# A change to a kernel

A Trainium2 kernel in raw Bass. Each change is traced through the code before it is run; then its result is given, and at the end why.

## The inputs

From the reference program:

~~~python
D_MODEL = 1024
BATCH = 1
SEQ = 256
DEPTH = 2
HEAD_DIM = 64
N_HEADS = D_MODEL // HEAD_DIM
N_KV_HEADS = 4
GROUP = N_HEADS // N_KV_HEADS
ROPE_THETA = 10000.0
RMS_EPS = 1e-6
NEG_INF = -1e30
POS_INF = 1e30
IDX_HEADS = 8
IDX_DIM = HEAD_DIM
DSA_TOPK = 256
DSA_Q_BLOCK = 128
CMP_LEN = 32
CMP_STRIDE = 16
CMP_HIDDEN = 256
SLC_LEN = 64
SLC_TOPN = 16
WINDOW = 512
NSA_Q_BLOCK = 64
N_NSA_BRANCH = 3
D_FF = 256 * ((8 * D_MODEL // 3 + 255) // 256)
N_EXPERTS = 8
TOP_K_EXPERTS = 2
D_FF_EXPERT = 7 * D_MODEL // 2
N_A_LAYERS = max(1, DEPTH // 2)
N_B_LAYERS = DEPTH - N_A_LAYERS
N_DENSE_LAYERS = (DEPTH + 1) // 2
N_MOE_LAYERS = DEPTH // 2
A_WIDTHS = (N_HEADS * HEAD_DIM, N_KV_HEADS * HEAD_DIM, N_KV_HEADS * HEAD_DIM, IDX_HEADS * IDX_DIM, IDX_DIM, IDX_HEADS)
A_IN = sum(A_WIDTHS)
B_IN = N_HEADS * HEAD_DIM + N_NSA_BRANCH * N_HEADS
KV_WIDTH = 2 * N_NSA_BRANCH * N_KV_HEADS * HEAD_DIM
F32 = jnp.float32
DEPTH_2 = 1
GRID_W = 64
CTX_LEN = 256
D_MIX = D_MODEL
def setup_inputs(seed=0):
    out = dict(first_inputs(seed))
    for name, value in second_inputs(seed + 1).items():
        if name != "x":
            out[name + "_2"] = value
    return out
def setup_inputs(seed=0):
    import zlib
    import numpy as np
    out = dict(_drawn_inputs(seed))
    spreads = {}
    factors = {'kv_gain': 3.488,
     'b_kv_ada': 8.0,
     'g_post_ffn_2': 4.748,
     'conv_b_2': 8.0,
     'mlstm_skip_2': 3.585,
     'b_router_group_2': 2.72,
     'b_router_expert_2': 8.0}
    for name, (base, spread) in spreads.items():
        noise = np.random.default_rng([zlib.crc32(name.encode()), seed]).standard_normal(out[name].shape)
        drawn = base * np.exp(spread * noise) if base else spread * noise
        out[name] = jnp.asarray(drawn.astype(out[name].dtype))
    for name, factor in factors.items():
        out[name] = (out[name] * factor).astype(out[name].dtype)
    return out
~~~

## The kernel

This version passes the check below. Parts that the changes do not touch are left out, as marked.

~~~python
import math
from contextlib import ExitStack
import numpy as np
import concourse.bass as bass
from concourse import mybir
F32 = mybir.dt.float32
I32 = mybir.dt.int32
ACT = mybir.ActivationFunctionType
ALU = mybir.AluOpType
AX = mybir.AxisListType.X
P = 128
D = 1024
KT = D // P
T = 256
NT = T // P
HD = 64
# ... lines 17 to 20 left out
NCMP = 15
D_FF = 2816
E1 = 8
F1 = 3584
E2 = 16
F2 = 512
# ... lines 27 to 32 left out
TAKEN = -3e38
SCALE = HD ** -0.5
NSLOT = 6
# ... lines 36 to 42 stand in the diff
    ("inv", 1), ("rank", E2), ("bwd", 1),
    ("before", P), ("iota", 96), ("part", 1), ("part64", 1),
    ("attn_gain", 2 * KT), ("ffn_gain", 2 * KT), ("kv_gain", KT), ("final_gain", KT),
    ("g_pre_mix", KT), ("g_post_mix", KT), ("g_pre_ffn", KT), ("g_post_ffn", KT),
    ("b_ada", 96), ("b_kv_ada", 16), ("b_ada_2", 48), ("c", KT), ("c2", KT * 2),
    ("router", KT * E1), ("router2", KT * 20), ("brouter2", 20), ("pe_k", 16), ("pe_v", 16),
# ... lines 49 to 54 stand in the diff
    for name, w in pack:
        off[name] = (n, w)
        n += w
# ... lines 58 to 60 left out
def program(nc, A, out):
    with ExitStack() as ctx:
        def sb(name, shape, dt=F32):
            return ctx.enter_context(nc.sbuf_tensor(name, shape, dt))
        def sem(name):
            return ctx.enter_context(nc.semaphore(name))
        def b3v(ap):
            return ap.rearrange("p (s n) -> p s n", s=2)
        ring = sb("ring", [P, NSLOT, SLOT])
        pack = sb("pack", [P, NPACK])
        posi = sb("posi", [P, T], I32)
# ... lines 72 to 85 left out
        tmp = sb("tmp", [P, 2, 512])
        cols = sb("cols", [P, 96])
        small = sb("small", [P, 12, 48])
        psum = ctx.enter_context(nc.psum_tensor("psum", [P, 8, 512], F32))
        def pk(name, *dims):
            o, w = OFF[name]
            ap = pack[:, o:o + w]
            if dims:
                ap = ap.rearrange(f"p (a b) -> p a b", a=dims[0])
            return ap
        def ar(o, n):
            return arena[:, o:o + n]
# ... lines 98 to 120 left out
        sg = ar(8192, 1024).rearrange("p (i a n) -> p i a n", i=2, a=2)
        hid = ar(9216, 1024).rearrange("p (i a n) -> p i a n", i=2, a=2)
# ... lines 123 to 146 left out
        flat = uT.rearrange("p a n -> p (a n)")
# ... lines 148 to 160 left out
        land = [sem(f"landed{i}") for i in range(NSLOT)]
        s_acc = sem("columns_weighted"); s_sums = sem("columns_summed")
        s_rsum = sem("row_sums"); s_rcopy = sem("row_sums_taken"); s_row = sem("modulation_row"); s_rowc = sem("modulation_row_taken")
        class Mix:
            def __init__(self, tag, E, F, N, nland, tab, few):
# ... lines 166 to 171 stand in the diff
                self.g, self.sg, self.u = sem(f"{tag}_gates_done"), sem(f"{tag}_silu_done"), sem(f"{tag}_ups_done")
                self.hid, self.dn = sem(f"{tag}_hidden_ready"), sem(f"{tag}_downs_done")
                self.s = sem(f"{tag}_scattered")
                self.yA, self.yV = sem(f"{tag}_rows_low"), sem(f"{tag}_rows_high")
                self.selg, self.v = sem(f"{tag}_scatter_ready"), sem(f"{tag}_vector_steps")
                self.slots = []
                self.land = [sem(f"{tag}_landed{i}") for i in range(nland)]
                self.tab = tab
                flat = uT.rearrange("p a n -> p (a n)")
                self.xg = flat[:, 0:KT * N].rearrange("p (k n) -> p k n", k=KT)
                self.silu = ar(8192, 8 * N).rearrange("p (i n) -> p i n", i=2)
                self.hidden = ar(8960, 8 * N).rearrange("p (i n) -> p i n", i=2)
                self.sums = ar(0, KT * N).rearrange("p (k n) -> p k n", k=KT)
# ... lines 185 to 193 stand in the diff
        vec = sem("vector_steps")
        consts = sem("consts_ready")
        s_cact = sem("c_activated")
# ... lines 197 to 213 left out
        s_a = sem("choices_ready"); s_tab = sem("tables_ready")
# ... lines 215 to 223 left out
        ident = pk("ident")
        stream, turn = [], list(range(NSLOT))
        landed = [0] * NSLOT
        place, freed = {}, {}
# ... lines 228 to 230 left out
        def add(name, src, a, b, rel=None, slot=None):
# ... lines 232 to 263 left out
        def add_ffn_in(c):
            f0, f1 = 512 * c, min(512 * c + 512, D_FF)
            end = -(-f1 // 256)
# ... lines 267 to 299 left out
        mix[0].slots = [next_slot() for _ in range(3)]
        HELD = next_slot()
        for n in range(2):
# ... lines 303 to 314 stand in the diff
            if n >= FIRST:
                freed[nm] = (s_acc, n + 1 - FIRST)
        jobs = []
        taken = {"A": 0, "V": 0}
        took_sem = {"A": act_took, "V": dve_took}
# ... lines 320 to 338 left out
        def bc(ap, a):
            return ap.rearrange("p (a n) -> p a n", a=1).to_broadcast([ap.shape[0], a, ap.shape[1]])
# ... lines 341 to 379 left out
        def _(pe):
            def chunk(name):
                slot, val, a, b = place[name]
                pe.wait_ge(land[slot], val)
# ... lines 384 to 451 left out
            def attention(kind, ks, vs, extra=None):
                units, base = att_units(kind), att_base[kind]
# ... lines 454 to 513 left out
            def ffn(names, half, ntot, X, base, ahead, between):
                def down(h):
                    dchunk = names[h // 2][2]
                    pe.wait_ge(s_hid, half + h + 1)
# ... lines 518 to 531 left out
                for h in range(ntot):
                    if h % 2 == 0:
                        ffn.g = names[h // 2][0]()
                    if half + h >= 2:
                        pe.wait_ge(s_sg, half + h - 1)
# ... lines 537 to 545 left out
                    if half + h >= 2:
                        pe.wait_ge(s_hid, half + h - 1)
# ... lines 548 to 571 left out
            def routing(m, X):
# ... lines 573 to 581 left out
                a, E = small[:, 0:2, 0:M.E], M.E
# ... lines 583 to 586 left out
                pe.matmul(b[:, 2 * E:3 * E], ones[:], a[:, 1, :], start=False, stop=True).then_inc(res, 1)
                settle()
                for bank, o in ((3, 46), (2, 54)):
                    if o == 54:
                        keep_busy(2, 0)
                        pe.wait_ge(s_lg, m + 1)
                    for q in range(4):
                        mm = pe.matmul(psum[:, bank, P * q:P * q + P], cols[:, o + q:o + q + 1].to_broadcast([P, P]), ident,
                                       start=True, stop=True)
                    mm.then_inc(s_gr, 1)
            def gather(M):
                N = M.N
# ... lines 599 to 605 stand in the diff
            def first_mixture():
                M = mix[0]
                N, CH = M.N, M.CH
                wg, wu = (slot_view(M.slots[r], KT, 512) for r in range(2))
                wd = slot_view(M.slots[2], 4, D)
                def block(out, w, x, c0, **kw):
                    for hc in range(2):
# ... lines 613 to 619 left out
                pe.wait_ge(s_tab, 1)
                def tile(q, W):
                    pe.wait_ge(M.xgA, q + 1)
                    pe.wait_ge(M.xgV, q + 1)
# ... lines 624 to 626 left out
                    with pe.Fori(0, CH) as c:
                        n = q * CH + c
                        for k in range(KT):
                            if k % 4 == 0:
                                pe.wait_ge(M.land[k // 4], n * 16 + 16)
# ... lines 632 to 636 left out
                        for k in range(KT):
                            if k % 4 == 0:
                                pe.wait_ge(M.land[2 + k // 4], n * 16 + 16)
# ... lines 640 to 643 left out
                        pe.wait_ge(M.sg, n + 1)
# ... lines 645 to 649 left out
                        for f in range(4):
                            if f in (0, 3):
                                pe.wait_ge(M.hid, n * 2 + (1 if f == 0 else 2))
                            if f % 2 == 0:
                                pe.wait_ge(M.land[4 + f // 2], n * 16 + 16)
# ... lines 655 to 657 left out
                            if f % 2:
                                mm.then_inc(M.dn, 1)
# ... lines 660 to 665 left out
                    mm.then_inc(M.tr, 1)
# ... lines 667 to 675 left out
                last = pe.value_load(M.tab[0:1, TABLE:TABLE + 1], min_val=0, max_val=TABLE - 2)
                wide = pe.value_load(M.tab[0:1, TABLE + 1:TABLE + 2], min_val=1, max_val=TABLE - 2)
                with pe.Fori(0, wide) as q:
                    tile(q, N)
                with pe.Fori(wide, last + 1) as q:
                    tile(q, M.few)
# ... lines 682 to 690 stand in the diff
                            r, j = HD * half, k + KT // 2 * half
                            mm = pe.matmul(psum[:, 4 + j // 2, T * (j % 2):T * (j % 2) + T],
                                           rows_by_slot[r:r + HD, P * k:P * k + P], M.selG[r:r + HD, :], start=False,
                                           stop=False, skip_group_check=True)
                    mm.then_inc(M.s, 1)
                pe.wait_ge(M.sel, 1)
                pe.wait_ge(*mark["byt"][-1])
                gather(M)
# ... lines 699 to 739 stand in the diff
                pe.wait_ge(M.yV, done)
                pe.wait_ge(M.selg, done)
# ... lines 742 to 1018 left out
            def head_scores(j):
                both, one = key_blocks(j)
# ... lines 1021 to 1032 left out
            def head_sums(j):
                both, one = key_blocks(j)
# ... lines 1035 to 1078 left out
            for n in range(2):
                w = chunk(f"out2.{n}")
                for i in range(2):
# ... lines 1082 to 1086 left out
                    for m, (jj, k) in enumerate(steps):
                        if first and k < 4:
                            pe.wait_ge(s_m, k + 1)
                        X = sq[:, k, :] if k < 4 else uf[:, k - 4, :]
                        mm = pe.matmul(b[:, T * jj:T * jj + T], w[:, k, 256 * i + P * jj:256 * i + P * jj + P], X,
                                       start=(m == 0 if first else k == 0), stop=(k == (3 if first else KT - 1)),
                                       skip_group_check=True)
# ... lines 1094 to 1122 left out
        def _(act):
# ... lines 1124 to 1138 left out
            def activate_c():
                act.wait_ge(s_pack, 16)
                co = OFF["c"][0]
                act.activation(cact[:], pack[:, co:co + 3 * KT], ACT.Silu).then_inc(s_cact, 1)
            def h_pairs(v):
                return lambda i: (s_hT, 4 * v - 3 + i)
            def shift(dst, s, signal=None):
# ... lines 1146 to 1149 left out
                if signal is not None:
                    act.wait_ge(s_shift, shift.n)
                    act.sem_inc(signal, 1)
            shift.n = 0
            def raws(r, rows=P, n=2):
# ... lines 1155 to 1160 left out
                act.activation(raw[0:rows, r % 2, 0:n, :], b[0:rows, 0:n, :], ACT.Copy).then_inc(act_took, 1)
# ... lines 1162 to 1168 left out
            def attention(kind):
                units, base, heads = att_units(kind), att_base[kind], {"dsa": 0, "nsa": 4}[kind]
                n = len(units)
                def exponentials(u):
                    L = units[u][3]
                    x = expo[u % 3].rearrange("p (j n) -> p j n", j=4)
                    act.wait_ge(s_scored, base + u + 1)
# ... lines 1176 to 1180 left out
                def turned_copy(u):
                    L = units[u][3]
                    nk, w = -(-L // P), min(P, L)
                    act.wait_ge(s_turn, base + u + 1)
                    act.activation(expoT[u % 2][0:w, 0:4 * P * nk].rearrange("p (a n) -> p a n", a=nk), turned(w, nk),
                                   ACT.Copy).then_inc(s_turned, 1)
                def row_copy(c):
                    r = 32 * (c % 3)
                    act.wait_ge(s_row, c + 1)
                    act.activation(mod_rows[c // 3][r:r + 2, :], psum[r:r + 2, 0, :], ACT.Copy).then_inc(s_rowc, 1)
                def heads_copy(g):
                    act.wait_ge(s_oT, heads + g + 1)
                    act.activation(oT[:, 2 * g:2 * g + 2, :], b3(psum[:, 1 + g, :], 2), ACT.Copy).then_inc(s_otook, 1)
# ... lines 1194 to 1203 left out
            def silu(half, n):
                for h in range(n):
                    act.wait_ge(s_g, half + h + 1)
                    if half + h >= 2:
                        act.wait_ge(s_hid, half + h - 1)
                    act.activation(sg[:, h % 2], b3(psum[:, h % 2, :], 2), ACT.Silu).then_inc(s_sg, 1)
            def top(n):
                act.wait_ge(s_top, n)
                act.activation(small[:, 5:7, 0:1], small[:, 5:7, 0:1], ACT.Exp).then_inc(s_e, 1)
            def routing(m):
# ... lines 1214 to 1222 left out
                for i in range(4):
                    ins = act.activation(b3(psum[:, 4 + i, :], 4), bc(zeros[:], 4), ACT.Copy)
                ins.then_inc(s_zero, 1)
                for i, (bank, dst) in enumerate(((3, wrow), (2, grow))):
# ... lines 1227 to 1233 stand in the diff
            def clear_low():
                act.activation(b3(psum[:, 2, :], 4), bc(zeros[:], 4), ACT.Copy).then_inc(mix[0].clA, 1)
            def first_mixture():
                M = mix[0]
                N, CH = M.N, M.CH
# ... lines 1239 to 1242 left out
                act.wait_ge(s_tab, 1)
                last = act.value_load(M.tab[0:1, TABLE:TABLE + 1], min_val=0, max_val=TABLE - 2)
                with act.Fori(0, last + 1) as q:
                    with act.Fori(0, CH) as c:
                        n = q * CH + c
                        act.wait_ge(M.g, n * 2 + 2)
                        act.activation(M.silu[:, 0, :], psum[:, 0, 0:4 * N], ACT.Silu).then_inc(M.sg, 1)
                    act.wait_ge(M.dn, q * (2 * CH) + 2 * CH)
                    act.activation(M.sums[:, 0:4, :], psum[:, 2, 0:4 * N].rearrange("p (k n) -> p k n", k=4),
                                   ACT.Copy).then_inc(M.ytA, 1)
                    act.wait_ge(M.gath, q + 2)
                    inputs(M)
                    act.wait_ge(M.tr, q + 1)
# ... lines 1256 to 1258 left out
            def second_mixture():
                M = mix[1]
                act.sem_inc(M.yA, 1)
# ... lines 1262 to 1271 stand in the diff
                    by_slot(M)
                return last + 2
            act.dma_start(posi[:], A["positions"][0:1, :].to_broadcast([P, T])).then_inc(s_pos, 16)
            norm(hT, h_pairs(1))
            for p in range(FIRST // 2):
                copy_job("mrow", tmp[:, p, :], lambda b: b)
# ... lines 1278 to 1304 left out
            for q, (r, m) in enumerate(rounds()):
                act.wait_ge(s_rsum, q + 1)
                act.activation(sum_rows[r][0:32 * m, :], psum[0:32 * m, 1 + q % 3, :], ACT.Copy).then_inc(s_rcopy, 1)
# ... lines 1308 to 1316 left out
            for n in range(2):
                b = next_job(act, "w1", "A")
                terms = cols[:, 88 + 2 * n:90 + 2 * n]
                act.activation(terms, b[:, 60:136:75], ACT.Copy).then_inc(s_pe, 1)
# ... lines 1321 to 1347 left out
            for i in range(2):
                act.wait_ge(s_xc, 2 * i + 2)
                act.activation(xm[:, 2 * i:2 * i + 2, 1, 1:1 + T], b3(psum[:, 6 + i, :], 2), ACT.Copy).then_inc(s_xctook, 1)
            for i in range(2):
                copy_job("xm", xm[:, 2 * i:2 * i + 2, 0, 1:1 + T], lambda b: b3(b, 2))
            for i in range(2):
                b = next_job(act, "z", "A")
                act.activation(zs[:, 2 * i:2 * i + 2, :], b3(b, 2), ACT.Silu).then_inc(act_took, 1)
# ... lines 1356 to 1380 left out
            for j in range(8):
                both, one = key_blocks(j)
# ... lines 1383 to 1420 left out
        def _(dve):
            count = {}
            def V(ins, s=None):
                s = s or vec
                count[s] = count.get(s, 0) + 1
                ins.then_inc(s, 1)
                dve.wait_ge(s, count[s])
# ... lines 1428 to 1430 left out
            tt, ts, stt = dve.tensor_tensor, dve.tensor_scalar, dve.scalar_tensor_tensor
# ... lines 1432 to 1483 left out
            def residual(gate, before=None):
                for i in range(4):
# ... lines 1486 to 1491 left out
                    dve.sem_inc(s_hT, 1)
# ... lines 1493 to 1500 left out
            def attention(kind, masks, gate=None):
                units, base = att_units(kind), att_base[kind]
                nbr = 3 if gate is not None else 1
                def scored(u):
                    g, t, br, L = units[u]
                    dve.wait_ge(s_qk, base + u + 1)
# ... lines 1507 to 1509 left out
                def combine(u):
                    g, t, br, L = units[u]
                    dve.wait_ge(s_pv, base + u + 1)
# ... lines 1513 to 1530 left out
                    if nbr == 1:
                        dve.sem_inc(s_o, 1)
# ... lines 1533 to 1539 left out
            def ffn_static(half, n):
                for h in range(n):
                    dve.wait_ge(s_sg, half + h + 1)
                    dve.wait_ge(s_u, half + h + 1)
                    if half + h >= 2:
                        dve.wait_ge(s_dn, half + h - 1)
# ... lines 1546 to 1553 left out
            def selection(M, step):
                iota = pk("iota")[:, 0:M.N]
                for t in range(NT):
                    ins = ts(M.pick[:, t, :], iota, cols[:, G1 + t:G1 + t + 1], None, ALU.is_equal)
                step(ins)
                for t in range(NT):
# ... lines 1560 to 1566 stand in the diff
                ts(slot_no, slot_no, float(M.N), None, ALU.add).then_inc(M.v, 1)
            def first_mixture(gate):
                M = mix[0]
                N, CH, STEPS = M.N, M.CH, 4
                dve.sem_inc(M.s, 1)
                dve.wait_ge(s_grt, 2)
                last = dve.value_load(M.tab[0:1, TABLE:TABLE + 1], min_val=0, max_val=TABLE - 2)
# ... lines 1574 to 1579 left out
                with dve.Fori(0, last + 1) as q:
# ... lines 1581 to 1591 left out
                    with dve.Fori(0, CH) as c:
                        n = q * CH + c
                        dve.wait_ge(M.sg, n + 1)
                        dve.wait_ge(M.ua, n + 1)
                        tt(M.hidden[:, 0, 0:3 * N], M.silu[:, 0, 0:3 * N], psum[:, 1, 0:3 * N], ALU.mult).then_inc(M.hid, 1)
                        dve.wait_ge(M.u, n * 2 + 2)
                        tt(M.hidden[:, 0, 3 * N:4 * N], M.silu[:, 0, 3 * N:4 * N], psum[:, 0, 4 * N:5 * N],
                           ALU.mult).then_inc(M.hid, 1)
                    dve.wait_ge(M.v, q * STEPS + STEPS)
                    dve.wait_ge(M.dn, q * (2 * CH) + 2 * CH)
# ... lines 1602 to 1604 left out
                    dve.wait_ge(M.tr, q + 1)
# ... lines 1606 to 1608 left out
                add_sums(gate, lambda i: dve.wait_ge(s_sumb, last * 3 + (i + 1)) if i < 3 else dve.wait_ge(M.s, last + 2))
            def second_mixture():
                M = mix[1]
                N, STEPS = M.N, 4
                S = 2 * N
                dve.wait_ge(s_grt, 4)
                V(dve.memset(M.selG[0:S, :], 0.0))
# ... lines 1616 to 1622 stand in the diff
                    k = [0]
                    def step(ins):
                        k[0] += 1
                        ins.then_inc(M.v, 1)
                        dve.wait_ge(M.v, q * STEPS + k[0])
                    dve.wait_ge(M.gath, q + 1)
# ... lines 1629 to 1636 stand in the diff
                    dve.wait_ge(M.v, q * STEPS + STEPS)
                    dve.wait_ge(M.gath, q + 2)
                    inputs(M)
                    dve.wait_ge(M.dn, q + 1)
                    dve.tensor_copy(rows_by_slot[N:2 * N, 0:512], psum[N:2 * N, 3, :]).then_inc(M.yV, 1)
                dve.wait_ge(M.s, last + 2)
            def add_sums(gate, bank_done):
                for j in range(KT):
# ... lines 1645 to 1648 left out
                    if j % 2:
                        V(ins)
                        dve.sem_inc(s_hT, 1)
                dve.sem_inc(s_y, 1)
# ... lines 1653 to 1660 left out
            def top2(m, lg, factor=None):
                M = mix[m]
                E, N = M.E, M.N
                shape = [P, NT, E]
                a, w, l2 = (small[:, o:o + 2, 0:E] for o in (0, 7, 9))
# ... lines 1666 to 1674 left out
                V(ts(p1, small[:, 5:7, 0:1], 1.0, None, ALU.add))
                V(dve.reciprocal(p1, p1))
                if factor is not None:
                    V(tt(p1, p1, factor, ALU.mult))
                V(tt(p2, p1, small[:, 5:7, 0:1], ALU.mult))
                b = next_job(dve, "rank", "V")
# ... lines 1681 to 1689 stand in the diff
                    V(dve.memset(tiles[:, E:E + 1], 0.0))
                    V(ts(base[:, 0:E], tiles[:, E:2 * E], -1.0, 1.0, ALU.mult, ALU.add))
                    V(tt(tiles[:, 0:E], tiles[:, 0:E], base[:, 0:E], ALU.mult))
# ... lines 1693 to 1699 stand in the diff
                    V(tt(l2[:, 0, :], l2[:, 0, :], tiles[:, E:2 * E], ALU.mult))
# ... lines 1701 to 1712 stand in the diff
                V(dve.tensor_reduce(table.rearrange("p (i a) -> p i a", a=1), past, AX, ALU.add))
                V(ts(table, table, float(rows - 1), None, ALU.min))
                if M.few:
                    V(ts(less, table, float(E), -float(E), ALU.is_ge, ALU.mult))
                    V(tt(table, table, less, ALU.add))
                    V(dve.tensor_copy(M.tab[:, TABLE + 1:TABLE + 2], incl[:, E - 1:E]))
# ... lines 1719 to 1731 left out
            dve.sem_inc(s_hT, 4)
# ... lines 1733 to 1739 left out
            dve.sem_inc(s_mod, 1)
# ... lines 1741 to 1759 left out
            dve.sem_inc(s_ang, 1)
# ... lines 1761 to 1982 left out
            def norm_residual(n, X, g):
                dve.wait_ge(*mark["ms"][n])
                V(dve.reciprocal(rstd[:], root[:]))
                dve.sem_inc(s_norm, 1)
                V(tt(xn[:], X[:], bc(rstd[:], KT), ALU.mult))
                for k in range(KT):
                    ins = stt(hT[:, k, :], xn[:, k, :], g[:, k:k + 1], hT[:, k, :], ALU.mult, ALU.add)
                    if k % 2:
                        V(ins)
                        dve.sem_inc(s_hT, 1)
# ... lines 1993 to 2020 left out
            for t in range(NT):
                for g in range(2):
                    stt(rows_out[:, t, 512 * g:512 * g + 512], psum[:, 2 * t + g, :], cols[:, t:t + 1],
                        rows_h[:, t, 512 * g:512 * g + 512], ALU.mult, ALU.add).then_inc(s_fin, 1)
        @block.gpsimd
        def _(pool):
            base = att_base["nsa"]
            for u, (g, t, br, L) in enumerate(att_units("nsa")):
# ... lines 2029 to 2031 left out
                o = rows_o[:, t, T * g:T * g + T]
                pool.wait_ge(s_pvread, base + u + 1)
# ... lines 2034 to 2039 stand in the diff
            def load(name, src=None, wait=True):
                slot, _, a, b = place[name]
                src = src if src is not None else SRC[name]
                if wait and occupant[slot] is not None:
                    sp.wait_ge(*freed[occupant[slot]])
                occupant[slot] = name
                sp.dma_start(ring[:, slot, 0:a * b].rearrange("p (a b) -> p a b", a=a), src).then_inc(land[slot], 16)
            SRC = dict(stream)
            names = [n for n, _ in stream]
            sp.dma_start(hT[:], A["x_t"][:, :, :]).then_inc(s_x, 16)
# ... lines 2050 to 2060 stand in the diff
                M = mix[0]
                return (M.g, M.u, M.dn)[i // 2], q * (2 * M.CH) + (2 * c + i % 2 + 1)
            M = mix[0]
            CH = M.CH
            for i in range(6):
                if i % 2 == 0:
                    sp.wait_ge(*freed[occupant[M.slots[i // 2]]])
# ... lines 2068 to 2070 left out
            sp.wait_ge(s_tab, 1)
            last = sp.value_load(M.tab[0:1, TABLE:TABLE + 1], min_val=0, max_val=TABLE - 2)
            with sp.Fori(0, last) as q:
                e = sp.value_load(M.tab[0:1, bass.ds(q, 1)], min_val=0, max_val=E1 - 1)
                for c in range(CH - 1):
                    for i in range(6):
                        sp.wait_ge(*granule_used(q, c, i))
                        granule(e, c + 1, i)
                e = sp.value_load(M.tab[0:1, bass.ds(q + 1, 1)], min_val=0, max_val=E1 - 1)
                for i in range(6):
                    sp.wait_ge(*granule_used(q, CH - 1, i))
                    granule(e, 0, i)
            e = sp.value_load(M.tab[0:1, bass.ds(last, 1)], min_val=0, max_val=E1 - 1)
            for c in range(CH - 1):
                for i in range(6):
                    sp.wait_ge(*granule_used(last, c, i))
                    granule(e, c + 1, i)
            for r in range(3):
                occupant[M.slots[r]] = f"first{r}"
                freed[f"first{r}"] = granule_used(last, CH - 1, 2 * r + 1)
# ... lines 2091 to 2098 stand in the diff
                    sp.wait_ge(s_m, 4)
                    sp.wait_ge(*mark["fT"][1])
# ... lines 2101 to 2111 stand in the diff
                sp.wait_ge(s_fin, i + 1)
                sp.dma_start(out[0].rearrange("(t p) n -> p t n", p=P)[:, t, 512 * g:512 * g + 512],
                             rows_out[:, t, 512 * g:512 * g + 512]).then_inc(s_out, 16)
            sp.wait_ge(s_out, 64)
def constants():
    C = {}
# ... lines 2118 to 2122 left out
    end = 16 * np.arange(NCMP)[None, None, :] + 31
# ... lines 2124 to 2130 left out
    C["iota"] = np.tile(np.arange(96), (P, 1))
# ... lines 2132 to 2211 left out
    A = {n: nc.dram_tensor(f"in_{n}", a.shape, mybir.dt.from_np(a.dtype), kind="ExternalInput").ap()
         for n, a in arrays.items()}
# ... lines 2214 to 2217 left out
~~~

## The check

Each version is built for the chip and then run in the instruction-level simulator with its race detector on. The run must end, and the outputs must be finite and agree with the reference within bounds. A version can fail by a data race, a semaphore race, a deadlock, NaN or inf, wrong values, a read of memory that it has not written, or a refusal by the build. The simulator fills memory that was never written with NaN and refuses most reads of bytes that still belong to an earlier tile.

## Change 1, to the kernel above

~~~diff
--- before.py
+++ after.py
@@ -36,7 +36,11 @@
 SLOT = 4096
 RR = (1, 2, 3, 4, 5)
 TABLE = 32
-assert E2 + 2 * T // 64 < TABLE
+LAST = 2 * TABLE + E2
+ROUND = 12582912.0
+FLOOR = 31 / 64
+SUB = 32
+assert E2 // 2 + 2 * T // SUB < TABLE
 PACK = [
     ("ident", 128),
     ("causal", NT * T), ("cmpneg", NT * NCMP), ("cmp01", NT * NCMP),
@@ -49,6 +53,7 @@
     ("w2k", 2 * P), ("w2v", 2 * HD), ("conv_w", 12), ("conv_b", 4), ("norm_w", 4), ("skip", 4),
     ("wblk", 3 * 4 * 4), ("wif", 12 * 2 * 8), ("bif", 2),
 ]
+WEIGHTS2 = ("w_gate_2", "w_up_2", "w_down_2")
 PACK2 = [("anticausal", NT * T), ("blkmask", 32), ("dftc", 2 * P), ("dftt", NT * T), ("dfts", NT * T), ("wfour", 4 * P)]
 def offsets(pack):
     off, n = {}, 0
@@ -166,6 +171,7 @@
                 self.E, self.N, self.CH = E, N, F // 512
                 self.halves = N == HD
                 self.few = few
+                self.gat = 256 if N == HD else 0
                 self.tiles_max = -(-T // N)
                 self.sel, self.gath = sem(f"{tag}_selection_ready"), sem(f"{tag}_gathered")
                 self.xgA, self.xgV = sem(f"{tag}_inputs_low"), sem(f"{tag}_inputs_high")
@@ -185,9 +191,11 @@
                 self.pick = score[:, 0:NT, 0:N]
                 self.selG = prob[:, 0, :]
                 self.ua = sem(f"{tag}_ups_of_three_done")
+                self.gB, self.uB = sem(f"{tag}_odd_gates_done"), sem(f"{tag}_odd_ups_done")
+                self.ht = sem(f"{tag}_hidden_turned")
                 self.clA, self.clV = sem(f"{tag}_cleared_low"), sem(f"{tag}_cleared_high")
                 self.ytA, self.ytV, self.tr = sem(f"{tag}_sums_low"), sem(f"{tag}_sums_high"), sem(f"{tag}_transposed")
-        mix = [Mix("m1", E1, F1, 96, 6, posi[:, 0:64], 80), Mix("m2", E2, F2, 64, 3, posi[:, 64:128], 0)]
+        mix = [Mix("m1", E1, F1, 96, 6, posi[:, 0:64], 80), Mix("m2", E2, F2, 64, 6, posi[:, 64:192], 0)]
         by_token = sq.rearrange("p a n -> p (a n)").rearrange("p (t n) -> p t n", t=NT)
         res = sem("results")
         act_took = sem("act_took"); dve_took = sem("dve_took")
@@ -303,12 +311,12 @@
             add_cols(f"win2.{n}", A["w_in_2"], 512 * n, 512 * n + 512)
         held = ring[:, HELD, :]
         act2 = held[:, 0:2048].rearrange("p (a n) -> p a n", a=4)
-        rows_h, rows_out = (ring[:, mix[0].slots[i], 0:2048].rearrange("p (t n) -> p t n", t=NT) for i in (1, 2))
+        rows_h, rows_out = (ar(o, 2048).rearrange("p (t n) -> p t n", t=NT) for o in (11296, 3072))
         AFTER_MOE1 = len(stream)
         add_cols("win2.2", A["w_in_2"], 1024, 1536)
         for n in range(2):
             add_cols(f"out2.{n}", A["w_out_2"], 512 * n, 512 * n + 512)
-        mix[1].slots = turn[0:3]
+        mix[1].slots = list(turn)
         def slot_view(slot, a, b):
             return ring[:, slot, 0:a * b].rearrange("p (a b) -> p a b", a=a)
         for n, nm in enumerate([f"ada0.{c}" for c in range(12)] + [f"{n}.{c}" for n, _, c in ada_rest]):
@@ -599,7 +607,8 @@
                 for k in range(KT):
                     for t in range(NT):
                         for hc in range(2):
-                            mm = pe.matmul(psum[HD * hc:HD * hc + HD, k // 4, N * (k % 4):N * (k % 4) + N],
+                            o = M.gat + N * (k % 4)
+                            mm = pe.matmul(psum[HD * hc:HD * hc + HD, k // 4, o:o + N],
                                            by_token[:, t, P * k + HD * hc:P * k + HD * hc + HD], M.pick[:, t, :],
                                            start=(t == 0), stop=(t == NT - 1), skip_group_check=True)
                 mm.then_inc(M.gath, 1)
@@ -682,9 +691,14 @@
             def second_mixture():
                 M = mix[1]
                 N = M.N
-                def chunk_of(q, r):
-                    pe.wait_ge(M.land[r], q * 16 + 16)
-                    return slot_view(M.slots[r], *((KT, 512) if r < 2 else (4, D)))
+                w = [slot_view(M.slots[3 * s + r], *((KT, 512) if r < 2 else (4, D))) for s in range(2) for r in range(3)]
+                def inward(s, r):
+                    for k in range(KT):
+                        for f in range(4):
+                            mm = pe.matmul(psum[SUB * f:SUB * f + SUB, r, P * s:P * s + P], M.xg[:, k, SUB * s:SUB * s + SUB],
+                                           w[3 * s + r][:, k, P * f:P * f + P], start=(k == 0), stop=(k == KT - 1),
+                                           skip_group_check=True)
+                    return mm
                 def scatter():
                     for k in range(KT // 2):
                         for half in range(2):
@@ -699,41 +713,41 @@
                 pe.wait_ge(s_zero, 2)
                 pe.wait_ge(s_grt, 4)
                 pe.wait_ge(s_tab, 2)
-                last = pe.value_load(M.tab[0:1, TABLE:TABLE + 1], min_val=0, max_val=TABLE - 2)
+                last = pe.value_load(M.tab[0:1, LAST:LAST + 1], min_val=0, max_val=TABLE - 2)
                 with pe.Fori(0, last + 1) as q:
-                    w = chunk_of(q, 0)
+                    even = pe.value_load(M.tab[0:1, bass.ds(q * 2, 1)], min_val=16, max_val=8 * E2)
+                    odd = pe.value_load(M.tab[0:1, bass.ds(q * 2 + 1, 1)], min_val=16, max_val=8 * E2)
                     pe.wait_ge(M.xgA, q + 1)
                     pe.wait_ge(M.xgV, q + 1)
-                    for f in range(4):
-                        for k in range(KT):
-                            for hc in range(2):
-                                o = P * f + HD * hc
-                                mm = pe.matmul(psum[HD * hc:HD * hc + HD, 0, N * f:N * f + N], w[:, k, o:o + HD],
-                                               M.xg[:, k, :], start=(k == 0), stop=(k == KT - 1),
-                                               skip_group_check=True)
-                    mm.then_inc(M.g, 1)
-                    w = chunk_of(q, 1)
-                    for f in range(4):
-                        for k in range(KT):
-                            for hc in range(2):
-                                o = P * f + HD * hc
-                                mm = pe.matmul(psum[HD * hc:HD * hc + HD, 1, N * f:N * f + N], w[:, k, o:o + HD],
-                                               M.xg[:, k, :], start=(k == 0), stop=(k == KT - 1),
-                                               skip_group_check=True)
-                    mm.then_inc(M.u, 1)
+                    pe.wait_ge(M.land[0], even)
+                    inward(0, 0).then_inc(M.g, 1)
+                    pe.wait_ge(M.land[3], odd)
+                    inward(1, 0).then_inc(M.gB, 1)
+                    pe.wait_ge(M.land[1], even)
+                    inward(0, 1).then_inc(M.u, 1)
+                    pe.wait_ge(M.land[4], odd)
+                    inward(1, 1).then_inc(M.uB, 1)
                     pe.wait_ge(M.yA, q + 1)
                     pe.wait_ge(M.yV, q + 1)
                     pe.wait_ge(M.selg, q + 1)
                     scatter()
+                    pe.wait_ge(M.hid, q + 1)
+                    for s in range(2):
+                        mm = pe.transpose(psum[:, 0, P * s:P * s + P], M.hidden[:, 0, P * s:P * s + P], ident)
+                    mm.then_inc(M.tr, 1)
                     pe.wait_ge(M.sel, q + 2)
-                    pe.wait_ge(M.hid, q + 1)
                     gather(M)
-                    w = chunk_of(q, 2)
+                    pe.wait_ge(M.ht, q + 1)
+                    pe.wait_ge(M.land[2], even)
+                    pe.wait_ge(M.land[5], odd)
                     for f in range(4):
                         for half in range(2):
-                            mm = pe.matmul(psum[HD * half:HD * half + HD, 2 + half, :], M.hidden[:, 0, N * f:N * f + N],
-                                           w[:, f, 512 * half:512 * half + 512], start=(f == 0), stop=(f == 3),
-                                           skip_group_check=True)
+                            for s in range(2):
+                                r = HD * half + SUB * s
+                                mm = pe.matmul(psum[r:r + SUB, 2 + half, :],
+                                               M.hidden[:, 1, P * s + SUB * f:P * s + SUB * f + SUB],
+                                               w[3 * s + 2][:, f, 512 * half:512 * half + 512], start=(f == 0), stop=(f == 3),
+                                               skip_group_check=True)
                     mm.then_inc(M.dn, 1)
                 done = last + 2
                 pe.wait_ge(M.yA, done)
@@ -1227,7 +1241,7 @@
                     act.wait_ge(s_gr, 2 * m + i + 1)
                     act.activation(dst, psum[:, bank, :], ACT.Copy).then_inc(s_grt, 1)
             def inputs(M):
-                act.activation(M.xg[:, 0:4, :], psum[:, 0, 0:4 * M.N].rearrange("p (k n) -> p k n", k=4),
+                act.activation(M.xg[:, 0:4, :], psum[:, 0, M.gat:M.gat + 4 * M.N].rearrange("p (k n) -> p k n", k=4),
                                ACT.Copy).then_inc(M.xgA, 1)
             def by_slot(M):
                 act.activation(rows_by_slot[0:M.N, 0:512], psum[0:M.N, 2, :], ACT.Copy).then_inc(M.yA, 1)
@@ -1262,10 +1276,12 @@
                 act.wait_ge(M.gath, 1)
                 inputs(M)
                 act.wait_ge(s_tab, 2)
-                last = act.value_load(M.tab[0:1, TABLE:TABLE + 1], min_val=0, max_val=TABLE - 2)
+                last = act.value_load(M.tab[0:1, LAST:LAST + 1], min_val=0, max_val=TABLE - 2)
                 with act.Fori(0, last + 1) as q:
-                    act.wait_ge(M.g, q + 1)
-                    act.activation(M.silu[:, 0, :], psum[:, 0, 0:4 * M.N], ACT.Silu).then_inc(M.sg, 1)
+                    act.wait_ge(M.gB, q + 1)
+                    act.activation(M.silu[:, 0, :], psum[:, 0, 0:2 * P], ACT.Silu).then_inc(M.sg, 1)
+                    act.wait_ge(M.tr, q + 1)
+                    act.activation(M.hidden[:, 1, :], psum[:, 0, 0:2 * P], ACT.Copy).then_inc(M.ht, 1)
                     act.wait_ge(M.gath, q + 2)
                     inputs(M)
                     act.wait_ge(M.dn, q + 1)
@@ -1560,7 +1576,7 @@
                     ins = stt(M.pick[:, t, :], iota, cols[:, G2 + t:G2 + t + 1], M.pick[:, t, :], ALU.is_equal, ALU.add)
                 ins.then_inc(M.sel, 1)
             def inputs(M):
-                dve.tensor_copy(M.xg[:, 4:8, :], psum[:, 1, 0:4 * M.N].rearrange("p (k n) -> p k n", k=4)).then_inc(M.xgV, 1)
+                dve.tensor_copy(M.xg[:, 4:8, :], psum[:, 1, M.gat:M.gat + 4 * M.N].rearrange("p (k n) -> p k n", k=4)).then_inc(M.xgV, 1)
             def weights_by_slot(M, S, step):
                 step(stt(tmp[0:S, 0, :], grow[0:S], slot_no[0:S], wrow[0:S], ALU.is_equal, ALU.mult))
                 tt(M.selG[0:S, :], tmp[0:S, 0, 0:T], tmp[0:S, 0, T:2 * T], ALU.add).then_inc(M.selg, 1)
@@ -1616,7 +1632,7 @@
                 V(dve.memset(rows_by_slot[0:S, :], 0.0))
                 dve.sem_inc(M.selg, 1)
                 dve.sem_inc(M.yV, 1)
-                last = dve.value_load(M.tab[0:1, TABLE:TABLE + 1], min_val=0, max_val=TABLE - 2)
+                last = dve.value_load(M.tab[0:1, LAST:LAST + 1], min_val=0, max_val=TABLE - 2)
                 dve.wait_ge(M.gath, 1)
                 inputs(M)
                 with dve.Fori(0, last + 1) as q:
@@ -1629,8 +1645,8 @@
                     step(ts(cols[:, G1:G1 + 4], cols[:, G1:G1 + 4], -float(N), None, ALU.add))
                     selection(M, step)
                     dve.wait_ge(M.sg, q + 1)
-                    dve.wait_ge(M.u, q + 1)
-                    tt(M.hidden[:, 0, :], M.silu[:, 0, :], psum[:, 1, 0:4 * N], ALU.mult).then_inc(M.hid, 1)
+                    dve.wait_ge(M.uB, q + 1)
+                    tt(M.hidden[:, 0, :], M.silu[:, 0, :], psum[:, 1, 0:2 * P], ALU.mult).then_inc(M.hid, 1)
                     dve.wait_ge(M.s, q + 1)
                     weights_by_slot(M, S, step)
                     assert k[0] == STEPS - 1
@@ -1681,9 +1697,17 @@
                 rkc = small[:, 7:10, 16:16 + E]
                 V(ts(rkc, b[:, 0:3 * E].rearrange("p (a n) -> p a n", a=3), float(D), None, ALU.mult), dve_took)
                 cnt, tiles, incl, base = rkc[:, 2, :], small[:, 4, 0:E], small[:, 4, 16:16 + E], small[:, 4, 32:32 + E]
-                V(ts(tiles, cnt, float(N), 1.0, ALU.is_gt, ALU.add))
-                for j in range(2, M.tiles_max):
-                    V(stt(tiles, cnt, float(N * j), tiles, ALU.is_gt, ALU.add))
+                if m == 0:
+                    V(ts(tiles, cnt, float(N), 1.0, ALU.is_gt, ALU.add))
+                    for j in range(2, M.tiles_max):
+                        V(stt(tiles, cnt, float(N * j), tiles, ALU.is_gt, ALU.add))
+                else:
+                    V(ts(tiles, cnt, 1 / SUB, -1 / SUB - FLOOR, ALU.mult, ALU.add))
+                    V(ts(tiles, tiles, ROUND, ROUND, ALU.add, ALU.subtract))
+                    V(ts(tiles, tiles, 1.0, 1.0, ALU.add, ALU.max))
+                    V(ts(l2, rkc[:, 0:2, :], 1 / SUB, -FLOOR, ALU.mult, ALU.add))
+                    V(ts(l2, l2, ROUND, ROUND, ALU.add, ALU.subtract))
+                    V(stt(rkc[:, 0:2, :], l2, float(SUB), rkc[:, 0:2, :], ALU.mult, ALU.add))
                 if M.few:
                     tiles, incl, base = small[:, 4, 0:2 * E], small[:, 4, 16:16 + 2 * E], small[:, 4, 32:32 + 2 * E]
                     V(ts(tiles[:, E:2 * E], cnt, float(M.few), None, ALU.is_le))
@@ -1693,7 +1717,11 @@
                 rows = tiles.shape[-1]
                 one = small[:, 6, 0:rows]
                 V(dve.memset(one, 1.0))
-                V(dve.tensor_tensor_scan(incl, one, tiles, 0.0, ALU.mult, ALU.add))
+                if m == 0:
+                    V(dve.tensor_tensor_scan(incl, one, tiles, 0.0, ALU.mult, ALU.add))
+                else:
+                    for a in range(2):
+                        V(dve.tensor_tensor_scan(incl[:, a::2], one[:, 0:E // 2], tiles[:, a::2], 0.0, ALU.mult, ALU.add))
                 V(tt(base, incl, tiles, ALU.subtract))
                 if M.few:
                     V(tt(l2[:, 0, :], base[:, E:2 * E], base[:, 0:E], ALU.subtract))
@@ -1701,12 +1729,28 @@
                     V(tt(base[:, 0:E], base[:, 0:E], l2[:, 0, :], ALU.add))
                     base = base[:, 0:E]
                 V(ts(base, base, float(N), None, ALU.mult))
+                if m:
+                    V(ts(base[:, 1::2], base[:, 1::2], float(SUB), None, ALU.add))
                 V(tt(rkc[:, 0:2, :], rkc[:, 0:2, :], bc(base, NT), ALU.add))
                 for i, oh in enumerate((oh1, oh2)):
                     V(tt(w, rkc[:, 0:2, :], oh, ALU.mult))
                     V(dve.tensor_reduce(cols3(54 + 2 * i), w, AX, ALU.add), s_lg if i else None)
                 V(dve.tensor_copy(slot_no, pk("part64" if m else "part")))
                 selection(M, V)
+                if m:
+                    flat = tmp.rearrange("p a n -> p (a n)")
+                    past, table, end = flat[:, 0:TABLE * E], flat[:, TABLE * E:TABLE * (E + 2)], small[:, 6, 16:17]
+                    V(tt(past.rearrange("p (i e) -> p i e", e=E),
+                         pk("iota")[:, 0:TABLE].rearrange("p (i a) -> p i a", a=1).to_broadcast([P, TABLE, E]), bc(incl, TABLE),
+                         ALU.is_ge))
+                    V(dve.tensor_reduce(table.rearrange("p (i a) -> p i a", a=2),
+                                        past.rearrange("p (i e a) -> p i a e", i=TABLE, a=2), AX, ALU.add))
+                    V(ts(table, table, float(E // 2 - 1), 16.0, ALU.min, ALU.mult))
+                    V(ts(M.tab[:, 0:2 * TABLE], table, 16.0, None, ALU.add))
+                    V(dve.tensor_copy(M.tab[:, 2 * TABLE:LAST], incl))
+                    V(tt(end, incl[:, E - 2:E - 1], incl[:, E - 1:E], ALU.max))
+                    V(ts(M.tab[:, LAST:LAST + 1], end, -1.0, None, ALU.add), s_tab)
+                    return
                 table, less, iota = small[:, 5, 16:48], small[:, 6, 16:48], pk("iota")[:, 0:TABLE]
                 past = tmp.rearrange("p a n -> p (a n)")[:, 0:TABLE * rows].rearrange("p (i e) -> p i e", e=rows)
                 V(tt(past, iota.rearrange("p (i a) -> p i a", a=1).to_broadcast([P, TABLE, rows]), bc(incl, TABLE), ALU.is_ge))
@@ -2034,6 +2078,19 @@
                 if br == 2:
                     pool.wait_ge(s_added, k)
                 pool.tensor_tensor(o, o, part_o[k % 2][:], ALU.add).then_inc(s_added, 1)
+            M = mix[1]
+            def expert(e, r):
+                pool.dma_start(ring[:, M.slots[3 + r], :], A[WEIGHTS2[r]][e]).then_inc(M.land[3 + r], 16)
+            for r, name in enumerate(("win2.2", "out2.0", "out2.1")):
+                assert place[name][0] == M.slots[3 + r]
+                pool.wait_ge(*freed[name])
+                expert(1, r)
+            pool.wait_ge(s_tab, 2)
+            for e in range(3, E2, 2):
+                tiles = pool.value_load(M.tab[0:1, 2 * TABLE + e - 2:2 * TABLE + e - 1], min_val=1, max_val=TABLE - 1)
+                for r in range(3):
+                    pool.wait_ge((M.gB, M.uB, M.dn)[r], tiles)
+                    expert(e, r)
         @block.sync
         def _(sp):
             occupant = [None] * NSLOT
@@ -2050,11 +2107,11 @@
             sp.dma_start(pack[:], A["pack"][:, :]).then_inc(s_pack, 16)
             for n in names[:BEFORE_MOE1]:
                 load(n)
-            WEIGHTS = (("moe_w_gate", "moe_w_up", "moe_w_down"), ("w_gate_2", "w_up_2", "w_down_2"))
+            WEIGHTS = ("moe_w_gate", "moe_w_up", "moe_w_down")
             def granule(e, c, i):
                 M = mix[0]
                 r, j = i // 2, i % 2
-                w = A[WEIGHTS[0][r]][bass.ds(e, 1)][:, c, :, SLOT // 2 * j:SLOT // 2 * j + SLOT // 2]
+                w = A[WEIGHTS[r]][bass.ds(e, 1)][:, c, :, SLOT // 2 * j:SLOT // 2 * j + SLOT // 2]
                 dst = ring[:, M.slots[r], SLOT // 2 * j:SLOT // 2 * j + SLOT // 2]
                 sp.dma_start(dst, w.rearrange("e p n -> p (e n)")).then_inc(M.land[i], 16)
             def granule_used(q, c, i):
@@ -2091,8 +2148,7 @@
             for n in names[AFTER_MOE1:]:
                 load(n)
             def expert(e, r):
-                w = A[WEIGHTS[1][r]][bass.ds(e, 1)]
-                sp.dma_start(ring[:, mix[1].slots[r], :], w.rearrange("e p n -> p (e n)")).then_inc(mix[1].land[r], 16)
+                sp.dma_start(ring[:, mix[1].slots[r], :], A[WEIGHTS2[r]][e]).then_inc(mix[1].land[r], 16)
             M = mix[1]
             for r in (1, 2, 0):
                 if r == 0:
@@ -2101,11 +2157,10 @@
                 sp.wait_ge(*freed[occupant[M.slots[r]]])
                 expert(0, r)
             sp.wait_ge(s_tab, 2)
-            last = sp.value_load(M.tab[0:1, TABLE:TABLE + 1], min_val=0, max_val=TABLE - 2)
-            with sp.Fori(0, last) as q:
-                e = sp.value_load(M.tab[0:1, bass.ds(q + 1, 1)], min_val=0, max_val=E2 - 1)
+            for e in range(2, E2, 2):
+                tiles = sp.value_load(M.tab[0:1, 2 * TABLE + e - 2:2 * TABLE + e - 1], min_val=1, max_val=TABLE - 1)
                 for r in range(3):
-                    sp.wait_ge((M.g, M.u, M.dn)[r], q + 1)
+                    sp.wait_ge((M.g, M.u, M.dn)[r], tiles)
                     expert(e, r)
             for i in range(4):
                 t, g = i // 2, i % 2
~~~

### Trace

1. The hunks, in order.
- Constants: LAST = 2·32+16 = 80, ROUND, FLOOR = 31/64, SUB = 32; the assertion becomes 8 + 512/32 = 24 < 32.
- `Mix`: `gat` is 256 for N = 64 and 0 otherwise; new semaphores gB, uB, ht; m2 gets six land semaphores and tab `posi[:, 64:192]`.
- rows_h and rows_out move from ring slots to arena 11296 and 3072; `mix[1].slots = list(turn)`.
- PE gather offset; second_mixture rewritten with two 32-slot halves, a transpose and a swapped operand order.
- ACT: input offset, table index, silu on gB, copy into `hidden[:, 1]`.
- DVE: input offset, hidden on uB, the counts, scan, base and table in top2.
- Pool: odd experts into slots[3..5]. SP: even experts into slots[0..2].

2. Table storage. `posi` is [128, 256] int32; 64:192 is 128 columns. LAST + 1 = 81 fits, and m1 keeps 0:64. Column 2e, 2e+1 of pair q is read at q·2 and q·2+1, q up to 30, hence below 64. Each of these reads comes after `s_tab` reaches 2, and DVE's own load comes after `s_grt` 4. The latter is a cross-engine event; PE issues that routing matmul after `s_lg` m+1, ACT then raises s_grt. `s_lg` is raised before `selection` and the table write. Does DVE load LAST before its write? The write is `V(..., s_tab)`, which waits on the count on DVE itself before returning, and second_mixture follows in DVE order. Closed.

3. Rounding of tile counts. cnt/32 − 1/32 − 31/64 = (cnt−1)/32 − 31/64. For cnt = 1: −0.484 rounds to 0, plus 1 gives 1. For cnt = 32: 31/32 − 31/64 = 0.484, rounds to 0, gives 1. For cnt = 33: 0.516, 1, gives 2. For cnt = 0: −0.516 rounds to −1, gives 0, max 1. ROUND = 1.5·2^23, so adding it leaves unit spacing; does one instruction with add then subtract keep the rounding? The Trainium skill's VectorE page gives fp32 internal compute, so the first result is rounded to fp32. Holds.

4. Slot numbers. rank r: r/32 − 31/64 rounds to floor(r/32): r = 0 gives 0, r = 31 gives 0.484 to 0, r = 32 gives 0.516 to 1. Then r + 32·floor(r/32): rank 32 goes to 64, the next pair tile's same half. Base is pair tile·64 plus 32 for odd experts. rkc rows 0:2 are ranks per token tile, multiplied later by one-hot; unused entries stay finite. l2 = `small[:, 9:11, 0:E]`, while rkc = `small[:, 7:10, 16:32]` and w = `small[:, 7:9, 0:16]`: columns 0:16 and 16:32 differ, so l2 leaves rkc alone. Is l2 still needed by an elided line? In the shown remainder it is used only under `M.few`. Closed.

5. Scan. `incl[:, a::2]` is 8 columns of stride 2, `one` 8 columns, tiles likewise: shapes agree. incl for even and odd experts are separate sums. base = incl − tiles. cols: tiles 0:16, incl 16:32, base 32:48 of row 4: disjoint.

6. Table. flat is 1024 columns: past 32·16 = 512, table `512:576` = TABLE·2 = 64 columns. Good. past[i, e] = i ≥ incl[e]. The reduce view is "p i a e" with the input read as (i e a), e = 8, a = 2; summing over e gives the expert's index within its parity. min 7, ·16, +16: expert pair 0 expects 16, pair 7 expects 128, equal to the load bound 8·16 = 128. `end` is `small[:, 6, 16:17]`; `one` is `small[:, 6, 0:16]` and the softmax part `small[:, 5:7, 0:1]` is finished. Does tmp still have users? selection and the first part precede; weights_by_slot comes later, on DVE. `tmp.rearrange` is called on a tensor handle, as the deleted-from path does with `tmp.rearrange("p a n -> p (a n)")` too. The return falls after `s_tab` rises. `iota` there is 96 wide with 0:32 taken. Closed.

7. Counts per parity: the even sum is at most 8 + 512/32 = 24, so last ≤ 23, within TABLE − 2. A lagging parity runs past its end with index 7 still resident, its selection columns empty or belonging to no token. Slot 64q + 32 + j with no token gives zero columns in pick, and zero hidden. Fine.

8. Ring waits by hand. SP loads expert 0 into slots[0..2], land = 16. For e = 2 it reads incl[0] at column 64+0 and waits M.g ≥ incl[0]: after that many tiles, expert 0's gate reads are over. Then land reaches 32. The last, e = 14, reads column 64+12. For r = 2, dn counts tiles. Pool: e = 3 reads column 64+1 = incl[1], waits gB, uB, dn. Does PE finish gate reads for s = 1 before gB? `inward(1,0)` carries it, and matmuls complete in order by the Trainium skill's TensorE page. Is the wait on land[0] with `even` a semaphore race? Next increment on land[0] needs M.g ≥ incl, which follows the last tile whose wait used the older value; each wait is for full multiples of 16. Ordered.
If the even parity has 9 tiles and odd 20, the gB count runs over all 20, and M.g likewise keeps rising; waits are ≥, and no load beyond e = 14 or 15 occurs. No deadlock.

9. Initial Pool loads. `freed[name]` for win2.2, out2.0, out2.1 is waited, with an assertion that these sit in slots 3..5. SP loads those three names with land[] semaphores of the ring; M.land[3..5] are separate. freed is evaluated when the pool block is traced after PE and DVE blocks, as SP's is. Pool waits for out2's final use, then writes. Pool's DMA is a plain same-dtype copy, legal. The tile address `A[...][e]` is [P, 4096]. SP's slots[0..2] keep `freed[occupant]`; with `turn` now rotated, occupant holds for these slots an earlier chunk. Closed.

10. PSUM in inward. Output is partitions 32f..32f+32, bank r, columns 128s..128s+128; stationary xg is [128, 32], moving w [128, 128]. Start quadrant 0/32/64/96 is legal. Groups for s = 0 and s = 1 share bank × quadrant: s = 1's start clears the bits after s = 0's chain has ended, data stay. The interleaving over f inside k uses different quadrants. Columns 0:256 are used, and gat = 256 puts gather at 256:512.
Gather with o = 256 + 64·(k%4) up to 512: fits one bank. Its k%4 groups end sequentially.

11. Bank conflicts. Bank 0 during tile q: PE gate writes s = 0, 1, raising gB; ACT silu waits gB. PE goes on to bank 1 (up), then scatter in banks 4–7, then waits hid (which needs sg) before the transpose into bank 0. ACT then reads bank 0 after tr, while PE waits sel then calls `gather(M)`, which writes bank 0 (k = 0..3) columns 256:512, all four... partitions 0..127. Is there anything between the transpose's tr and the gather that makes PE wait for ACT's copy into `hidden[:, 1]`? The printed order is `mm.then_inc(M.tr, 1)`, `pe.wait_ge(M.sel, q + 2)`, `gather(M)`, `pe.wait_ge(M.ht, q + 1)`. The ht wait stands after the gather. sel q+2 comes from DVE's selection, which runs before hidden in DVE order, so it is already met when hid is. gather's leading lines, 599 to 605, are partly elided; the shown head is `N = M.N` and the seen loop starts at `for k`. A wait there would have to serve both mixtures.

12. The collision, followed. ACT waits tr ≥ q+1, then reads bank 0 columns 0:256, all partitions. At the same point PE is free to write bank 0 columns 256:512, all partitions, start=True. The bytes differ, yet the Trainium skill's PSUM page says a different address in the same bank × quadrant still collides between a TensorE write and a ScalarE read, and asks for a guard per bank × quadrant. Does hid, selg or yA order it? hid precedes the transpose; yA belongs to the previous tile's dn. None follows the transpose. In the earlier form gather came after hid alone, by which time silu had read bank 0 and DVE had read bank 1, so no reader remained. The new ACT copy is that reader.

13. Remaining places. The down matmul: stationary `hidden[:, 1, 128s+32f …]` is [128, 32], output row 64·half + 32s, bank 2 + half; consistent with rows_by_slot 0:64 from bank 2 and 64:128 from bank 3. Transposed hidden gives partition = feature within 128, column = 32f + slot: consistent. hidden sizes 8N = 512 as 2 × 256: fit. Whether the arena overlap of rows_h at 11296 and rows_out at 3072 is free cannot be settled, as the arena map is left out.

14. Forecast: arithmetic, tables and ring handshakes close. The first fault met is on tile 0: the gather's PE writes to bank 0 against ACT's copy of the transposed hidden, with only `M.ht` after the gather. A bank conflict reported as a data race is expected; the only escape is a wait in gather's left-out opening lines.

Verdict before the run: it fails with a data race (chance of passing: 20 in 100).

### Result

The version failed with a data race.

~~~text
PsumBankConflict: PSUM bank conflict (core 0): Activation READ(psum) and the earlier PE WRITE(psum) both use PSUM bank 0, partitions 0-31, and nothing orders them: the earlier instruction is PE instruction #14121 and engine Activation is only synchronized with PE instructions through #14110.
Prior Instruction I-4277 :  PE Matmult out=[dt.float32@psum_set+384:[[4096, 64], [1, 64]]] in=[dt.float32@score_set+256:[[768, 128], [1, 64]], dt.float32@sq_set+1280:[[2048, 128], [1, 64]]] start_tensor_calc=False stop_tensor_calc=True tile_size=(128, 64) tile_position=(0, 0) 
Current Instruction I-5376 : ACT Activation wait:S[m2_transposed]>=R[Activation_tmp_5371] out=[dt.float32@arena_set+9216:[[13632, 128], [1, 256]]] in=[dt.float32@psum_set:[[4096, 128], [1, 256]], 0, 1, 0] func=ActivationFunctionType.Copy  update:S[m2_hidden_turned]++1
~~~

## Trying a fix

Step 12 found this: I-5376 is the `Copy` of `psum[:, 0, 0:2 * P]` that raises `M.ht`, and I-4277, PE instruction #14121, is the gather's write at column 384 of bank 0. ACT is synchronized only through #14110; `M.ht` must be awaited before `gather(M)`.

~~~diff
--- before.py
+++ after.py
@@ -737,6 +737,6 @@
                     mm.then_inc(M.tr, 1)
                     pe.wait_ge(M.sel, q + 2)
+                    pe.wait_ge(M.ht, q + 1)
                     gather(M)
-                    pe.wait_ge(M.ht, q + 1)
                     pe.wait_ge(M.land[2], even)
                     pe.wait_ge(M.land[5], odd)
~~~

With `M.ht` awaited first, ACT has finished reading bank 0 before the gather writes it; DVE's read of bank 1 is already covered by `M.hid`. No deadlock arises, since the copy needs only `M.tr`, raised earlier. No count changes. The remaining risk is a hidden fault: `rows_h` and `rows_out` in the partly unseen arena, or the new table's values. The arithmetic and ring waits hold on paper, so passing is likelier than not. Chance of passing: 82 in 100.

The patched version passed the check.

The run confirms that waiting for `M.ht` before `gather(M)` removes the conflict; the patched version was not run on a chip. The patch cures the fault. It gives up the overlap of the gather with ACT's copy, including the matmuls for k = 4 to 7, which write bank 1 and would not need that wait. No part of the change was run alone.

## Why change 1 failed

The deciding rule is order by bank and quadrant, from the Trainium skill's PSUM page. That page measured a TensorE write against a ScalarE read at disjoint columns: an error, with readers mostly getting wrong data. A run on a chip would be harmed if the two overlap; this kernel was not run on one. Before the change, `M.hid`, which follows `M.sg`, protected the gather, because silu was the last reader of bank 0.

The trace in hindsight. The forecast was right, by the true cause: steps 11 and 12 decided it. Step 11 is false in "gather's leading lines, 599 to 605, are partly elided": the hunk at 599 has seven old lines, 599 to 605, beginning with `for k in range(KT):`, directly after `N = M.N`. Step 14 is therefore false in "the only escape is a wait in gather's left-out opening lines"; no line of `gather` is left out. Step 9's shape of `A[...][e]` follows from the removed SP line, which viewed one expert as "e p n -> p (e n)" and sent it to a whole slot of 4096 columns. Step 13's arena doubt rests on left-out lines. The patched version keeps the new places of `rows_h` and `rows_out` and passed, so the check found no fault in them. "Tile 0" is likely; the message prints no loop count.

To carry over. When a change adds a ScalarE or VectorE read of a PSUM bank between TensorE writes, check that the next TensorE write to the same bank and quadrant is ordered after that read, by a wait on it or on an event that follows it, even when the columns are disjoint.
